# One transformer layer with three-branch attention, pooling branch and gated feed-forward

A Trainium2 kernel in Tile, and a series of changes to it. Each change is traced through the code, then its result is given.

The kernel keeps activations as high and low float32r halves in `hh` and `hl`, and `Ring` streams weights by DMA through `wr` and splits them in the same way, so that `mm3` sums three partial products in one PSUM bank. The first phase builds normalised, rotated keys (`KHL`), values (`V2`), queries (`QP`), compressed keys and values (`Kc`, `Vc`) and a pooled branch. The attention phase runs 32 units, one per head and uncompressed branch, with `Cmp` supplying the compressed branch: `scores` makes causal softmax rows, `values` transposes and multiplies them, and `fill` places gate projections behind chosen attention matmuls with `tc.issue_after`. The last phase mixes the branches, adds the residual, and runs a convolved, gated feed-forward block. The framework derives all waits from tile accesses, gives each tag a fixed number of slots, and stacks the pools in SBUF and PSUM.

## The kernel

This version passes the check below.

~~~python
import math
from contextlib import ExitStack
import ml_dtypes
import numpy as np
import concourse.bass as bass
import concourse.tile as tile
from concourse import mybir
from concourse._compat import with_exitstack
F32 = mybir.dt.float32
F32R = mybir.dt.float32r
BF16 = mybir.dt.bfloat16
AF = mybir.ActivationFunctionType
ALU = mybir.AluOpType
AX = mybir.AxisListType
PSUM = bass.MemoryType.PSUM
P = 128
S = 512
D = 1024
NB = S // P
KC = D // P
DH = 64
NH = 16
DFF = 2752
NFT = 43
NG = 22
EPS = 1e-6
NEG = -1e30
_PAR = [
    ("ident", 128), ("fn", 8), ("psc", 4), ("conv", NFT * 4), ("b1", 2), ("vrow", 1),
    ("cos", 128), ("sin", 128), ("nw", 256), ("pos", 32), ("icnt", 64),
]
_OFF = {}
_o = 0
for _n, _w in _PAR:
    _OFF[_n] = (_o, _w)
    _o += _w
NPAR = _o
NKEEP = _OFF["cos"][0]
PBASE = [0, 128, 384, 768]
TBASE = [0, 512, 1024, 896]
TGROUPS = ((0,), (1, 3), (2,))
NCAUS = 1280
PBB = 3
DEPTH = 1
NF1 = 8
NPRE = 2
SB = 3
SHORT = 0
PW = 1
RW = "tile"
ORD = 0
SQE = (0, 1, 0, 1, 0, 0, 1, 1)
TW = (0,) * 6
PIW = (1,) * 4
POW = (0,) * 4
HB = 6
KQ = 3
CW = 1
TAIL = 5
KCAST = (1, 0, 0, 0, 0, 0, 0, 0)
WARM = 15
WKN = {0: 1, 1: 3, 2: 2, 4: 2}
START = ((2, 2, 2, 2), (1, 1, 1, 1))
SS = (0, 0, 0, 0)
ST = (1, 1, 1)
@with_exitstack
def layer(ctx: ExitStack, tc: tile.TileContext, par, masks, xT, w_kva, w_tm, w_fm, w_pl, w_pbr,
          w_ab, w_o, w_up, w_dn, w_dl, cw1, cw2, outT):
    nc = tc.nc
    v, a, g, pe = nc.vector, nc.scalar, nc.gpsimd, nc.tensor
    cnt = [0]
    def nm(s):
        cnt[0] += 1
        return f"{s}{cnt[0]}"
    def pool(stack, name, **kw):
        return stack.enter_context(tc.tile_pool(name=name, bufs=1, **kw))
    def r32(ap):
        return ap.bitcast(F32)
    def split(hi, lo, src, scale=None, eng=None, cast=None):
        if scale is None:
            if cast is None:
                a.activation(hi, src, AF.Copy)
            else:
                cast.tensor_copy(hi, src)
            (eng or v).tensor_tensor(lo, src, r32(hi), ALU.subtract)
        else:
            a.activation(hi, src, AF.Copy, scale=scale)
            v.scalar_tensor_tensor(lo, src, scale, r32(hi), ALU.mult, ALU.subtract)
    def mm3(ps, pairs, first=True, last=True):
        n = len(pairs)
        for i, ((sh, sl), (mh_, ml_)) in enumerate(pairs):
            pe.matmul(ps, sh, mh_, start=first and i == 0, stop=False)
            pe.matmul(ps, sh, ml_, start=False, stop=False)
            pe.matmul(ps, sl, mh_, start=False, stop=last and i == n - 1)
    cp = pool(ctx, "cp")
    xp = pool(ctx, "xp")
    ypp = pool(ctx, "ypp")
    wr = pool(ctx, "wr")
    mix = ExitStack()
    qo = pool(mix, "qo")
    kvp = pool(mix, "kvp")
    psg = pool(ctx, "psg", space=PSUM)
    kv = ExitStack()
    pss = pool(kv, "pss", space=PSUM)
    pst = pool(kv, "pst", space=PSUM)
    pso = pool(kv, "pso", space=PSUM)
    preq = ExitStack()
    pp = pool(preq, "pp")
    pre = ExitStack()
    p1 = pool(pre, "p1", side="right")
    def bank(p, tag, name, bufs):
        return p.tile([P, S], F32, tag=tag, name=nm(name), bufs=bufs)
    bank_g = lambda n: bank(psg, "g", n, 2)
    bank_s = lambda n: bank(pss, "s", n, SB)
    bank_t = lambda n: bank(pst, "t", n, 5 - SB)
    bank_o = lambda n: bank(pso, "o", n, 1)
    if WARM:
        wu = p1.tile([P, 256], BF16, name="wu")
        v.memset(wu, 0.0)
        wps = bank_o("wu")
        for _ in range(WARM):
            pe.matmul(wps[:, :256], wu[:, :P], wu, start=True, stop=True)
    class Ring:
        def __init__(self, p, half, bufs):
            self.p, self.half, self.bufs = p, half, bufs
        def __call__(self, src, w, n, eng=None, cast=None):
            st = self.p.tile([P, 1024], F32, tag="st", name=nm("st"), bufs=self.bufs[0])
            nc.sync.dma_start(st[:, :n * w], src)
            out = []
            per = self.half // w
            for i in range(0, n, per):
                m = min(per, n - i)
                hi = self.p.tile([P, self.half], F32R, tag="hi", name=nm("hi"), bufs=self.bufs[1])
                lo = self.p.tile([P, self.half], F32R, tag="lo", name=nm("lo"), bufs=self.bufs[1])
                split(hi[:, :m * w], lo[:, :m * w], st[:, i * w:(i + m) * w], eng=eng, cast=cast)
                out += [(hi[:, j * w:(j + 1) * w], lo[:, j * w:(j + 1) * w]) for j in range(m)]
            return out
    ring = Ring(wr, 512, (2, 6))
    pk = cp.tile([P, NKEEP], F32, name="pk")
    pl_ = p1.tile([P, NPAR - NKEEP], F32, name="pl_")
    def pv(n):
        o, w = _OFF[n]
        return pk[:, o:o + w] if o < NKEEP else pl_[:, o - NKEEP:o - NKEEP + w]
    ident = pv("ident")
    fn, psc, b1 = pv("fn"), pv("psc"), pv("b1")
    conv = pv("conv").rearrange("p (t c) -> p t c", c=4)
    eps = cp.tile([P, 1], F32, name="eps")
    g.memset(eps, EPS)
    ones = cp.tile([P, P], F32R, name="ones")
    ones_f = p1.tile([P, P], F32, name="ones_f")
    g.memset(ones_f, 1.0)
    g.tensor_copy(ones, ones_f)
    rstd = cp.tile([P, NB], F32, name="rstd")
    nrstd = cp.tile([P, NB], F32, name="nrstd")
    rstdb = cp.tile([P, S], F32, name="rstdb")
    def norm_scales(ssum, rt, p, banks, bufs=6):
        sh = p.tile([P, S], F32R, tag="t2k", name=nm("sh"), bufs=bufs)
        sl = p.tile([P, S], F32R, tag="t2k", name=nm("sl"), bufs=bufs)
        split(sh, sl, ssum)
        ps = banks[0]("nsum")
        pe.matmul(ps, ones, sh, start=True, stop=False)
        pe.matmul(ps, ones, sl, start=False, stop=True)
        sr = p.tile([P, S], F32, tag="t2k", name=nm("sr"), bufs=bufs)
        a.activation(sr, ps, AF.Sqrt, bias=eps, scale=1.0 / D)
        tp = banks[1]("ntp")
        for b in range(NB):
            pe.transpose(tp[:, b * P:(b + 1) * P], sr[:, b * P:(b + 1) * P], ident)
        v.reciprocal(rt, tp.rearrange("p (b q) -> p b q", q=P)[:, :, 0])
        bp = banks[2]("nbp")
        for b in range(NB):
            pe.matmul(bp[:, b * P:(b + 1) * P], rt[:, b:b + 1].to_broadcast([P, P]), ident, start=True, stop=True)
        v.tensor_copy(rstdb, bp)
    def sq_add(ssum, src, k, p, eng, bufs=6):
        if k == 0:
            a.activation(ssum, src, AF.Square)
        else:
            sq = p.tile([P, S], F32, tag="t2k", name=nm("sq"), bufs=bufs)
            a.activation(sq, src, AF.Square)
            eng.tensor_tensor(ssum, ssum, sq, ALU.add)
    hh = [xp.tile([P, S], F32R, tag=f"hh{k}", name=f"hh{k}") for k in range(KC)]
    hl = [xp.tile([P, S], F32R, tag=f"hl{k}", name=f"hl{k}") for k in range(KC)]
    KHL = kvp.tile([P, 2, 2, 2, S], F32R, name="KHL")
    V2 = [[kvp.tile([P, 2, P], F32R, name=f"V2{b}{t}") for t in range(NB)] for b in range(2)]
    Kc = kvp.tile([P, 608], F32R, name="Kc")
    g.memset(r32(Kc), 0.0)
    Vc = kvp.tile([P, 2, P], F32R, name="Vc")
    gt = kvp.tile([P, NB, 48], F32, name="gt")
    ssum = p1.tile([P, S], F32, tag="t2k", name="ssum", bufs=6)
    kva = [bank_g("ka"), bank_g("ka"), bank_t("ka"), bank_t("ka")]
    wk = []
    for k in range(KC):
        if k == 0:
            xa = ypp.tile([P, KC + S], F32, tag="yp0", name="x0")
            nc.sync.dma_start(xa, xT[:, :KC + S])
            an, xs = xa[:, :KC], xa[:, KC:]
            an_ = p1.tile([P, KC], F32, name="an")
            v.tensor_copy(an_, an)
        else:
            xs = ypp.tile([P, S], F32, tag=f"yp{k}", name=f"x{k}")
            nc.sync.dma_start(xs, xT[:, KC + k * S:KC + (k + 1) * S])
        if k in WKN:
            nk = WKN[k]
            wk += ring(w_kva[:, len(wk) * 304:(len(wk) + nk) * 304], 304, nk, cast=KCAST[k] and v or None)
        if k == 3:
            nc.sync.dma_start(pk, par[:, :NKEEP])
        if k == KC - 1:
            nc.sync.dma_start(pl_, par[:, NKEEP:])
        split(hh[k], hl[k], xs, (an_ if k else an)[:, k:k + 1])
        sq_add(ssum, xs, k, p1, SQE[k] and v or g)
        for t in range(NB):
            tt = slice(t * P, (t + 1) * P)
            pe.matmul(kva[t][:, :304], hh[k][:, tt], wk[k][0], start=k == 0, stop=False)
            pe.matmul(kva[t][:, :304], hl[k][:, tt], wk[k][0], start=False, stop=False)
            pe.matmul(kva[t][:, :304], hh[k][:, tt], wk[k][1], start=False, stop=k == KC - 1)
    for t in range(NB):
        raw = ypp.tile([P, S], F32, tag=f"yp{t}", name=f"raw{t}")
        (a.copy if t % 2 else v.tensor_copy)(raw[:, :304], kva[t][:, :304])
        kva[t] = raw
    norm_scales(ssum, rstd, p1, (bank_o, bank_o, bank_o))
    v.tensor_scalar(nrstd, rstd, -1.0, None, ALU.mult)
    tabC, tabS = [None] * 4, [None] * 4
    nw = pv("nw").rearrange("p (s d) -> p s d", d=DH)
    wq = p1.tile([P, DH], F32, name="wq")
    g.tensor_scalar(wq, nw[:, 0], DH ** -0.5, None, ALU.mult)
    cos = pv("cos").rearrange("p (b d) -> p b d", d=32)
    sin = pv("sin").rearrange("p (b d) -> p b d", d=32)
    for i in (1, 2, 3, 0):
        tp_ = pp if i == 0 else p1
        C = tp_.tile([P, NB, DH], F32, name=f"C{i}")
        T = tp_.tile([P, NB, DH], F32, name=f"T{i}")
        w = wq if i == 0 else nw[:, i]
        wn = p1.tile([P, 32], F32, name=f"wn{i}")
        g.tensor_scalar(wn, w[:, 32:64], -1.0, None, ALU.mult)
        for h in range(2):
            wb = w[:, 32 * h:32 * h + 32].unsqueeze(1).to_broadcast([P, NB, 32])
            g.tensor_tensor(C[:, :, 32 * h:32 * h + 32], cos, wb, ALU.mult)
        g.tensor_tensor(T[:, :, 0:32], sin, wn.unsqueeze(1).to_broadcast([P, NB, 32]), ALU.mult)
        g.tensor_tensor(T[:, :, 32:64], sin, w[:, 0:32].unsqueeze(1).to_broadcast([P, NB, 32]), ALU.mult)
        tabC[i], tabS[i] = C, T
    mk = cp.tile([P, 2 * S], BF16, name="mk")
    nc.sync.dma_start(mk, masks)
    mcaus, mcmp = mk[:, :S], mk[:, S:]
    def head_norm_rope(ps, n, t, tab):
        def sc():
            return pp.tile([P, 4, DH], F32, tag="h1k", name=nm("h"), bufs=HB)
        x_, y_, z_ = sc(), sc(), sc()
        x_, y_, z_ = x_[:, :n], y_[:, :n], z_[:, :n]
        a.activation(x_, ps, AF.Copy, scale=rstd[:, t:t + 1])
        a.activation(y_, x_, AF.Square)
        ss = pp.tile([P, 4], F32, tag="hss", name=nm("hss"), bufs=4)
        v.tensor_reduce(ss[:, :n], y_, AX.X, ALU.add)
        a.activation(ss[:, :n], ss[:, :n], AF.Sqrt, bias=eps, scale=1.0 / DH)
        for h in range(2):
            s_, d_ = 32 * (1 - h), 32 * h
            g.tensor_tensor(z_[:, :, d_:d_ + 32], x_[:, :, s_:s_ + 32],
                            tabS[tab][:, t, d_:d_ + 32].unsqueeze(1).to_broadcast([P, n, 32]), ALU.mult)
        v.tensor_tensor(y_, x_, tabC[tab][:, t].unsqueeze(1).to_broadcast([P, n, DH]), ALU.mult)
        v.tensor_tensor(y_, y_, z_, ALU.add)
        rs = pp.tile([P, 4], F32, tag="hrs", name=nm("hrs"), bufs=4)
        v.reciprocal(rs[:, :n], ss[:, :n])
        v.tensor_tensor(y_, y_, rs[:, :n].unsqueeze(2).to_broadcast([P, n, DH]), ALU.mult)
        return y_
    def tok_gemm(ws, n):
        for t in range(NB):
            ps = bank_s("tg")
            tt = slice(t * P, (t + 1) * P)
            for k, (H, L) in enumerate(ws):
                pe.matmul(ps[:, :n], hh[k][:, tt], H, start=k == 0, stop=False)
                pe.matmul(ps[:, :n], hl[k][:, tt], H, start=False, stop=False)
                pe.matmul(ps[:, :n], hh[k][:, tt], L, start=False, stop=k == KC - 1)
            yield t, ps
    def tm_weights(i):
        return ring(w_tm[:, i, :1024], 256, 4, TW[i] and g) + ring(w_tm[:, i, 1024:], 256, 4, TW[i] and g)
    heads = lambda ap: ap.rearrange("p (h d) -> p h d", d=DH)
    kcd = [[p1.tile([P, 2, DH], F32, name=f"kcd{i}{t}") for t in range(NB)] for i in range(2)]
    for t, ps in enumerate(kva):
        kr = head_norm_rope(heads(ps[:, 0:128]), 2, t, 1)
        g.tensor_copy(kcd[0][t], kr[:, 0:2])
        a.activation(kcd[1][t], heads(ps[:, 128:256]), AF.Copy, scale=rstd[:, t:t + 1])
        a.activation(gt[:, t], ps[:, 256:304], AF.Copy, scale=nrstd[:, t:t + 1])
    def kv_group(b):
        for t, ps in tok_gemm(tm_weights(b), 256):
            vin = heads(ps[:, 128:256])
            vh = V2[b][t][:, :, 0:DH]
            a.activation(vh, vin, AF.Copy, scale=rstd[:, t:t + 1])
            v.scalar_tensor_tensor(V2[b][t][:, :, DH:P], vin, rstd[:, t:t + 1], r32(vh), ALU.mult, ALU.subtract)
            kr = head_norm_rope(heads(ps[:, 0:128]), 2, t, 2 + b)
            HL = pp.tile([P, 2, 2, 2, DH], F32R, tag="kq", name=nm("kd"), bufs=KQ)
            krb = kr[:, 0:2].unsqueeze(2).to_broadcast([P, 2, 2, DH])
            a.activation(HL[:, 0], krb, AF.Copy)
            v.tensor_tensor(HL[:, 1], krb, r32(HL[:, 0]), ALU.subtract)
            tp = bank_t("kt")
            for j in range(2):
                for G in range(2):
                    o = (2 * j + G) * P
                    pe.transpose(tp[:, o:o + P], r32(HL[:, j, G]).rearrange("p a d -> p (a d)"), ident)
            a.activation(KHL[:, b].rearrange("p j G s -> p (j G) s")[:, :, t * P:(t + 1) * P],
                         tp.rearrange("p (c q) -> p c q", q=P), AF.Copy)
    QP = [None] * 8
    def q_group(gq):
        qp = [qo.tile([P, 2, S], F32R, tag="qo", name=nm("qp"), bufs=8) for _ in range(2)]
        QP[2 * gq:2 * gq + 2] = qp
        for t, ps in tok_gemm(tm_weights(2 + gq), 256):
            qr = head_norm_rope(heads(ps[:, :256]), 4, t, 0)
            d2 = pp.tile([P, 4, 2, DH], F32R, tag="kq", name=nm("qd"), bufs=KQ)
            a.activation(d2[:, :, 0], qr, AF.Copy)
            v.tensor_tensor(d2[:, :, 1], qr, r32(d2[:, :, 0]), ALU.subtract)
            tp = bank_t("qt")
            for h in range(4):
                pe.transpose(tp[:, h * P:(h + 1) * P], r32(d2[:, h]).rearrange("p a d -> p (a d)"), ident)
            t4 = tp.rearrange("p (h q) -> p h q", q=P)
            tt = slice(t * P, (t + 1) * P)
            a.activation(qp[0][:, :, tt], t4[:, 0:2], AF.Copy)
            v.tensor_copy(qp[1][:, :, tt], t4[:, 2:4])
    def fm_tile(ws, ht, hl_):
        ps = bank_g("fm")
        mm3(ps, [(w, (ht[k], hl_[k])) for k, w in enumerate(ws)])
        return ps
    ypool = [None] * 8
    plh, pll = [None] * 4, [None] * 4
    pld = [None] * 4
    def t2k(n, dt=F32):
        return p1.tile([P, S], dt, tag="t2k", name=nm(n), bufs=6)
    def pool_in(gi):
        w = 2 << gi
        ps = fm_tile(ring(w_fm[gi], P, KC, PIW[gi] and g), hh, hl)
        u = t2k("pu")
        v.tensor_tensor(u, ps, rstdb, ALU.mult)
        cur = u
        for s_ in range(gi + 1):
            sh = 1 << s_
            nx = t2k("pa")
            g.tensor_copy(nx[:, :sh], cur[:, :sh])
            g.tensor_tensor(nx[:, sh:], cur[:, sh:], cur[:, :S - sh], ALU.add)
            cur = nx
        ic = pv("icnt")[:, 16 * gi:16 * gi + 16]
        g.tensor_tensor(cur[:, :16], cur[:, :16], ic, ALU.mult)
        v.scalar_tensor_tensor(u, cur, 1.0 / w, u, ALU.mult, ALU.subtract)
        pt_ = qo.tile([P, 2, S], F32R, tag="qo", name=nm("pli"), bufs=8)
        split(pt_[:, 0], pt_[:, 1], u)
        pld[gi] = pt_
    def pool_mix():
        st = t2k("plw")
        wl = [t2k("plw", F32R) for _ in range(2)]
        nc.sync.dma_start(st, w_pl)
        split(wl[0], wl[1], st)
        for gi in range(4):
            ps2 = bank_g("pl")
            sl = slice(gi * P, gi * P + P)
            mm3(ps2, [((wl[0][:, sl], wl[1][:, sl]), (pld[gi][:, 0], pld[gi][:, 1]))])
            pt_ = qo.tile([P, 2, S], F32R, tag="qo", name=nm("plo"), bufs=8)
            plh[gi], pll[gi] = pt_[:, 0], pt_[:, 1]
            split(plh[gi], pll[gi], ps2, psc[:, gi:gi + 1])
    def pool_out(c):
        ws = ring(w_pbr[c], P, 8, POW[c] and g)
        for j in range(2):
            ps = bank_g("pb")
            mm3(ps, [(ws[2 * k + j], (plh[k], pll[k])) for k in range(4)])
            yp = ypp.tile([P, S], F32, tag=f"yp{2 * c + j}", name=f"yp{2 * c + j}")
            a.activation(yp, ps, AF.Copy, scale=0.5)
            ypool[2 * c + j] = yp
    Xs = [None, None]
    cx = [None, None]
    def cmp_in(i):
        XX = p1.tile([P, 2, 3, 528], F32R, tag="X", name=nm("X"))
        Xs[i] = XX
        g.memset(r32(XX), 0.0)
        X = (XX[:, 0], XX[:, 1])
        split(X[0][:, 2, 0:32:2], X[1][:, 2, 0:32:2], pv("pos")[:, 16 * i:16 * i + 16])
        for G in range(2):
            tp = bank_t("ct")
            for t in range(NB):
                dup = p1.tile([P, 2, DH], F32, tag="dup", name=nm("dup"), bufs=3)
                g.tensor_copy(dup, kcd[i][t][:, G].unsqueeze(1).to_broadcast([P, 2, DH]))
                pe.transpose(tp[:, t * P:(t + 1) * P], dup.rearrange("p a d -> p (a d)"), ident)
            for lo_, dst, src in ((0, slice(0, S), slice(0, S)), (64, slice(0, S - 1), slice(1, S))):
                rr = slice(lo_, lo_ + 64)
                split(X[0][rr, G, dst], X[1][rr, G, dst], tp[rr, src])
    def cmp_hid(i):
        X = Xs[i]
        hp = bank_g("hp")
        hv = hp[:, :192].rearrange("p (j g n) -> p j g n", j=2, n=32)
        for c in range(2):
            for p_, (wh, wl) in enumerate(ring(cw1[i, :, c * 1024:(c + 1) * 1024], P, 8, CW and g)):
                q_ = 8 * c + p_
                mv = X[:, :, :, 2 * q_:2 * q_ + 497:16]
                pe.matmul(hv, wh, mv, start=q_ == 0, stop=False)
                pe.matmul(hv[:, 0], wl, mv[:, 0], start=False, stop=q_ == 15)
        hs = pp.tile([P, 96], F32, tag="hs", name=nm("hs"))
        v.tensor_copy(hs, hp[:, 96:192])
        v.tensor_tensor(hs, hs, hp[:, :96], ALU.add)
        bias = pp.tile([P, 1], F32, tag="cb", name=nm("cb"))
        v.tensor_tensor(bias, hs[:, 64:65], b1[:, i:i + 1], ALU.add)
        cx[i] = pp.tile([P, 64], F32, name=f"cx{i}")
        v.tensor_scalar(cx[i], hs[:, 0:64], bias, None, ALU.add)
    def cmp_out(i):
        x_ = cx[i]
        y_ = pp.tile([P, 64], F32, tag="cy", name=nm("cy"))
        v.tensor_tensor(y_, x_, x_, ALU.mult)
        v.tensor_scalar(y_, y_, 0.044715, 1.0, ALU.mult, ALU.add)
        v.tensor_tensor(y_, y_, x_, ALU.mult)
        a.activation(y_, y_, AF.Tanh, scale=math.sqrt(2.0 / math.pi))
        v.tensor_scalar(x_, x_, 0.5, None, ALU.mult)
        v.scalar_tensor_tensor(x_, y_, 1.0, x_, ALU.add, ALU.mult)
        w2 = pp.tile([P, 2, DH], F32, tag="w2", name=nm("w2"))
        nc.sync.dma_start(w2[:, 0], cw2[i])
        wd = [pp.tile([P, 2, DH], F32R, tag=f"w2d{j}", name=nm("w2d")) for j in range(2)]
        split(wd[0], wd[1], w2[:, 0:1].to_broadcast([P, 2, DH]))
        kp = bank_o("kp")
        if i == 0:
            hd = [pp.tile([P, 64], F32R, name=f"hd{j}") for j in range(2)]
            split(hd[0], hd[1], x_)
            mm3(kp[:, :64], [([t_.rearrange("p a d -> p (a d)") for t_ in wd], hd)])
            for G in range(2):
                o = 96 + 256 * G
                split(Kc[:, o:o + 32], Kc[:, o + 128:o + 160], kp[:, 32 * G:32 * G + 32])
        else:
            hd = [pp.tile([P, 2, 4, 32], F32R, name=f"hv{j}") for j in range(2)]
            xb = x_.rearrange("p (g n) -> p g n", n=32).unsqueeze(2).to_broadcast([P, 2, 4, 32])
            split(hd[0], hd[1], xb)
            for G in range(2):
                s2 = [t_[:, G].rearrange("p r n -> p (r n)") for t_ in hd]
                mm3(kp[:, G * DH:(G + 1) * DH], [(s2, (wd[0][:, 0], wd[1][:, 0]))])
            split(Vc[:, :, 0:DH], Vc[:, :, DH:P], heads(kp[:, :P]))
    def sig2(ps, z):
        v.tensor_tensor(z, ps, rstdb, ALU.mult)
        a.activation(z, z, AF.Tanh, scale=0.5)
        return z
    def f_g0(c, ps, p):
        z = sig2(ps, p.tile([P, S], F32, tag="zg", name=nm("zg")))
        v.scalar_tensor_tensor(ypool[c], z, 1.0, ypool[c], ALU.add, ALU.mult)
    kv_group(0)
    for gi in range(4):
        pool_in(gi)
    kv_group(1)
    cmp_in(0)
    q_group(0)
    pool_mix()
    q_group(1)
    cmp_hid(0)
    cmp_in(1)
    pool_out(0)
    pool_out(1)
    q_group(2)
    pool_out(2)
    pool_out(3)
    cmp_hid(1)
    pre.close()
    q_group(3)
    mid = ExitStack()
    mp = pool(mid, "mp", side="right")
    for c in range(NPRE):
        f_g0(c, fm_tile(ring(w_fm[4 + c], P, KC), hh, hl), mp)
    cmp_out(0)
    cmp_out(1)
    mid.close()
    gf = gt.rearrange("p b c -> p (b c)")
    a.activation(gf, gf, AF.Exp)
    v.tensor_scalar(gf, gf, 1.0, None, ALU.add)
    v.reciprocal(gf, gf)
    gth = gt.rearrange("p b (h c) -> p b h c", c=3)
    preq.close()
    sg = pool(mix, "sg")
    at = ExitStack()
    ap_ = pool(at, "ap", side="right", reuse_waits=RW)
    sg1 = [None] * 8
    def f_g1(c, ps, p):
        sg1[c] = sg.tile([P, S], F32, name=f"sg{c}")
        sig2(ps, sg1[c])
    PARTS = 8
    SLOTS = 2 * NH * (sum(SS) + sum(ST)) + sum(map(sum, START)) - (START[1][0] if len(START) > 1 else 0) - SHORT
    tiles = [(f_g0, c, 4 + c) for c in range(NPRE, 8)] + [(f_g1, c, 12 + c) for c in range(NF1)]
    fetched = {}
    def fetch(n):
        if n < len(tiles) and n not in fetched:
            fetched[n] = ring(w_fm[tiles[n][2]], P, KC, g if PW else None)
    slots, parts = [0], [0]
    def slot(n, after):
        for _ in range(n):
            slots[0] += 1
            fill(min(slots[0], SLOTS) * (len(tiles) * PARTS - TAIL) // SLOTS, after)
    def fill(upto, after):
        for p_ in range(parts[0], upto):
            parts[0] += 1
            t, part = divmod(p_, PARTS)
            with tc.issue_after(after.ins):
                if part == 0:
                    fetch(t)
                    fetched[t] = (fetched[t], bank_g("fm"))
                ws, ps = fetched[t]
                per = KC // PARTS
                ks = range(part * per, (part + 1) * per)
                mm3(ps, [(ws[k], (hh[k], hl[k])) for k in ks], first=part == 0, last=part == PARTS - 1)
            if part == 2:
                fetch(t + 1)
            if part == PARTS - 1:
                tiles[t][0](tiles[t][1], ps, ap_)
    class Cmp:
        def __init__(self, h0):
            self.h0 = h0
        def score(self):
            G = self.h0 // 8
            ps = bank_s("sc")
            for r in range(4):
                q_ = QP[(self.h0 + r) // 2][:, r % 2]
                for j in range(2):
                    o = 96 + 128 * (2 * G + j) - 32 * r
                    pe.matmul(ps, Kc[:, o:o + P], q_, start=r == 0 and j == 0, stop=r == 3 and j == 1)
            self.st = ap_.tile([P, S], F32, tag="ce", name=nm("cst"))
            v.tensor_tensor(self.st, ps, mcmp, ALU.add)
        def soft(self):
            tq = bank_s("scq")
            for i in range(NB):
                pe.transpose(tq[:, i * P:(i + 1) * P], self.st[:, i * P:(i + 1) * P], ident)
            s3 = tq.rearrange("p (b n) -> p b n", n=32)
            nm_ = ap_.tile([P, 16], F32, tag="cnm", name=nm("cnm"))
            v.tensor_reduce(nm_, s3, AX.X, ALU.max, negate=True)
            e = ap_.tile([P, 16, 32], F32, tag="ce", name=nm("ce"))
            v.tensor_tensor(e, s3, nm_.unsqueeze(2).to_broadcast([P, 16, 32]), ALU.add)
            a.activation(e, e, AF.Exp)
            sm = ap_.tile([P, NB, 4], F32, tag="csm", name=nm("csm"))
            v.tensor_reduce(sm.rearrange("p b h -> p (b h)"), e, AX.X, ALU.add)
            v.reciprocal(sm, sm)
            v.tensor_tensor(sm, sm, gth[:, :, self.h0:self.h0 + 4, 0], ALU.mult)
            v.tensor_scalar(sm[:, 0], sm[:, 0], pv("vrow"), None, ALU.mult)
            smb = sm.rearrange("p b h -> p (b h)").unsqueeze(2).to_broadcast([P, 16, 32])
            g.tensor_tensor(e, e, smb, ALU.mult)
            self.e = e
        def turn(self):
            tps = bank_t("pct")
            for i in range(NB):
                pe.transpose(tps[:, i * P:(i + 1) * P], self.e[:, 4 * i:4 * i + 4].rearrange("p h n -> p (h n)"), ident)
            self.out = [ap_.tile([P, S], F32R, tag=f"pc{j}", name=nm("pc")) for j in range(2)]
            split(self.out[0], self.out[1], tps)
    work = {}
    def scores(u):
        h, b = u // 2, u % 2
        G = h // 8
        if b == 0:
            for w in (u, u + 1):
                work[w] = (ap_.tile([P, NCAUS], F32, tag="pb", name=nm("pb"), bufs=PBB),
                           ap_.tile([P, NB], F32, tag="sm", name=nm("sm"), bufs=4),
                           ap_.tile([P, NB], F32, tag="nm", name=nm("nm"), bufs=4))
        pb, sm, nm_ = work[u]
        def soft(w, i, ps):
            n = (i + 1) * P
            pb, sm, nm_ = work[w]
            p_ = pb[:, PBASE[i]:PBASE[i] + n]
            v.tensor_tensor_reduce(p_, ps, mcaus[:, S - n:], -1.0, 3e38, ALU.add, ALU.min, nm_[:, i:i + 1])
            a.activation(p_, p_, AF.Exp, bias=nm_[:, i:i + 1], scale=-1.0, accum_out=sm[:, i:i + 1])
        for i in range(b, NB):
            n = (i + 1) * P
            ps = bank_s("ss")
            q_ = QP[h // 2][:, h % 2, i * P:(i + 1) * P]
            both = i == 0
            out = ps[:, :2 * n].rearrange("p (b s) -> p b s", b=2) if both else ps[:, :n]
            k_ = [KHL[:, :, j, G, :n] if both else KHL[:, b, j, G, :n] for j in range(2)]
            pe.matmul(out, q_, k_[0], start=True, stop=False)
            last = pe.matmul(out, q_, k_[1], start=False, stop=True)
            slot(SS[i] + (START[u][i] if u < len(START) else 0), last)
            if both:
                soft(u, i, ps[:, :n])
                soft(u + 1, i, ps[:, n:2 * n])
            else:
                soft(u, i, ps[:, :n])
        v.reciprocal(sm, sm)
        v.tensor_tensor(sm, sm, gth[:, :, h, 1 + b], ALU.mult)
        for i in range(NB):
            n = (i + 1) * P
            g.tensor_tensor(pb[:, PBASE[i]:PBASE[i] + n], pb[:, PBASE[i]:PBASE[i] + n],
                            sm[:, i:i + 1].to_broadcast([P, n]), ALU.mult)
        return pb
    oh, ol = [None] * 8, [None] * 8
    def values(u, pb, pc):
        h, b = u // 2, u % 2
        G, r = h // 8, h % 4
        ph = ap_.tile([P, NCAUS], F32R, tag="pth", name=nm("pth"), bufs=2)
        pl = ap_.tile([P, NCAUS], F32R, tag="ptl", name=nm("ptl"), bufs=2)
        if b == 0:
            cur["op"] = bank_o("op")
        op = cur["op"]
        for js in TGROUPS:
            tp = bank_t("tp")
            o = TBASE[js[0]]
            n = 0
            for j in js:
                for i in range(j, NB):
                    last = pe.transpose(tp[:, n:n + P], pb[:, PBASE[i] + j * P:PBASE[i] + (j + 1) * P], ident)
                    n += P
            slot(ST[TGROUPS.index(js)], last)
            split(ph[:, o:o + n], pl[:, o:o + n], tp[:, :n])
            for j in js:
                w = (NB - j) * P
                for part, pt_ in enumerate((ph, pl)):
                    pe.matmul(op[:, j * P:], V2[b][j][:, G], pt_[:, TBASE[j]:TBASE[j] + w],
                              start=b == 0 and j == 0 and part == 0, stop=False)
        if b == 0:
            return
        for part in range(2):
            last = pe.matmul(op, Vc[32 * r:32 * r + 32, G], pc.out[part][32 * r:32 * r + 32], start=False,
                             stop=part == 1)
        if u == NU - 1:
            fill(len(tiles) * PARTS, last)
        if h % 2 == 0:
            cur["of"] = ap_.tile([P, S], F32, tag="of", name=nm("of"))
        of = cur["of"]
        rr = slice(64 * (h % 2), 64 * (h % 2) + 64)
        a.activation(of[rr], op[:64], AF.Copy)
        v.tensor_tensor(of[rr], op[64:128], of[rr], ALU.add)
        if h % 2:
            ot = qo.tile([P, 2, S], F32R, tag="qo", name=nm("oT"), bufs=8)
            oh[h // 2], ol[h // 2] = ot[:, 0], ot[:, 1]
            split(oh[h // 2], ol[h // 2], of)
    cur = {}
    NU = 2 * NH
    pcs = [Cmp(4 * q_) for q_ in range(4)]
    fetch(0)
    pbs = [None] * NU
    for u in range(NU + DEPTH):
        if u == ORD:
            pcs[0].score()
            pcs[0].soft()
        if u < NU:
            pbs[u] = scores(u)
        if u == max(ORD, DEPTH - 1):
            pcs[0].turn()
        w = u - DEPTH
        if w >= 0:
            values(w, pbs[w], pcs[w // 8])
            nq = w // 8 + 1
            if nq < 4:
                if w % 8 == 4:
                    pcs[nq].score()
                elif w % 8 == 5:
                    pcs[nq].soft()
                elif w % 8 == 7:
                    pcs[nq].turn()
    at.close()
    kv.close()
    post = ExitStack()
    pq = pool(post, "pq", side="right")
    psm = pool(ctx, "psm", space=PSUM)
    mh = [pq.tile([P, S], F32R, name=f"mh{c}") for c in range(8)]
    ml = [pq.tile([P, S], F32R, name=f"ml{c}") for c in range(8)]
    def fm2(src, ht, hl_):
        ps = bank(psm, "m", "fm", 6)
        mm3(ps, [(w, (ht[k], hl_[k])) for k, w in enumerate(ring(src, P, KC))])
        return ps
    for c in range(8):
        if c < NF1:
            z = sg1[c]
        else:
            z = sig2(fm2(w_fm[12 + c], hh, hl), pq.tile([P, S], F32, tag="zg", name=nm("zg"), bufs=2))
        ya = fm2(w_ab[c], oh, ol)
        v.scalar_tensor_tensor(z, z, 1.0, ya, ALU.add, ALU.mult)
        v.scalar_tensor_tensor(z, z, 0.5, ypool[c], ALU.mult, ALU.add)
        split(mh[c], ml[c], z)
    x1 = [ypp.tile([P, S], F32, tag=f"yp{c}", name=f"x1_{c}") for c in range(8)]
    h2h = [xp.tile([P, S], F32R, tag=f"hh{k}", name=f"h2h{k}") for k in range(KC)]
    h2l = [xp.tile([P, S], F32R, tag=f"hl{k}", name=f"h2l{k}") for k in range(KC)]
    ssum = pq.tile([P, S], F32, name="ssum2")
    rt2 = cp.tile([P, NB], F32, name="rt2")
    for c in range(8):
        nc.sync.dma_start(x1[c], xT[:, KC + c * S:KC + (c + 1) * S])
    for c in range(8):
        ps = fm2(w_o[c], mh, ml)
        v.tensor_tensor(x1[c], ps, x1[c], ALU.add)
        split(h2h[c], h2l[c], x1[c], fn[:, c:c + 1])
        sq_add(ssum, x1[c], c, pq, g, 4)
    norm_scales(ssum, rt2, pq, (bank_g, bank_g, bank_g), 4)
    post.close()
    mix.close()
    fp = pool(ctx, "fp")
    gh = [fp.tile([P, S], F32R, name=f"gh{j}") for j in range(NG - 1)]
    gl = [fp.tile([P, S], F32R, name=f"gl{j}") for j in range(NG - 1)]
    gs = fp.tile([P, S], F32R, name="gs")
    def conv_tile(t):
        ps = fm2(w_up[t], h2h, h2l)
        u = fp.tile([P, S], F32, tag="u", name=nm("u"), bufs=2)
        v.tensor_tensor(u, ps, rstdb, ALU.mult)
        c = fp.tile([P, S], F32, tag="c", name=nm("c"), bufs=3)
        a.activation(c, u, AF.Identity, bias=conv[:, t, 3:4], scale=conv[:, t, 2:3])
        v.scalar_tensor_tensor(c[:, 1:], u[:, :S - 1], conv[:, t, 1:2], c[:, 1:], ALU.mult, ALU.add)
        v.scalar_tensor_tensor(c[:, 2:], u[:, :S - 2], conv[:, t, 0:1], c[:, 2:], ALU.mult, ALU.add)
        return c
    for j in range(NG):
        if j == 0:
            c = conv_tile(0)
            rows = 64
            cv = fp.tile([P, S], F32, tag="c", name=nm("cv"), bufs=3)
            a.activation(cv[:64], c[64:128], AF.Copy)
            cg = c
        else:
            cg = conv_tile(2 * j - 1)
            cv = conv_tile(2 * j)
            rows = P
        a.activation(cg[:rows], cg[:rows], AF.Silu)
        v.tensor_tensor(cg[:rows], cg[:rows], cv[:rows], ALU.mult)
        if j == 0:
            split(gs[:64], gs[64:], cg[:64])
        else:
            split(gh[j - 1], gl[j - 1], cg)
    wlh = fp.tile([P, 1024], F32R, name="wlh")
    wll = fp.tile([P, 1024], F32R, name="wll")
    wls = wr.tile([P, 1024], F32, tag="st", name="wls", bufs=ring.bufs[0])
    for h in range(2):
        nc.sync.dma_start(wls[64 * h:64 * h + 64], w_dl)
    split(wlh, wll, wls)
    for c in range(8):
        sl = slice(c * P, (c + 1) * P)
        cols = [slice(0, S)] if c < 7 else [slice(h * S // 2, (h + 1) * S // 2) for h in range(2)]
        banks = [bank(psm, "m", "dn", 6) for _ in cols]
        ws = []
        for q_ in range(3):
            ws += ring(w_dn[c, :, q_ * 896:(q_ + 1) * 896], P, 7)
            if q_ < 2:
                for ps, cs in zip(banks, cols):
                    mm3(ps[:, cs], [(ws[k], (gh[k][:, cs], gl[k][:, cs])) for k in range(7 * q_, 7 * q_ + 7)],
                        first=q_ == 0, last=False)
        for ps, cs in zip(banks, cols):
            mm3(ps[:, cs], [(ws[k], (gh[k][:, cs], gl[k][:, cs])) for k in range(14, 21)], first=False, last=False)
            pe.matmul(ps[:, cs], wlh[:, sl], gs[:, cs], start=False, stop=False)
            pe.matmul(ps[:, cs], wll[:64, sl], gs[:64, cs], start=False, stop=True)
            o = fp.tile([P, S], F32, tag="o", name=nm("o"), bufs=2)
            v.tensor_tensor(o[:, cs], ps[:, cs], x1[c][:, cs], ALU.add)
            nc.sync.dma_start(outT[sl, cs], o[:, cs])
def _tables():
    t = np.arange(S)
    half = DH // 2
    fr = (np.float32(10000.0) ** (-np.arange(half, dtype=np.float32) / np.float32(half))).astype(np.float32)
    ang = (t.astype(np.float32)[:, None] * fr[None, :]).astype(np.float32)
    blk = lambda m: m.reshape(NB, P, -1).transpose(1, 0, 2).reshape(P, -1).astype(np.float32)
    q = np.arange(P)
    icnt = np.ones((4, 16), np.float32)
    for gi in range(4):
        w = 2 << gi
        icnt[gi] = w / np.minimum(np.arange(16) + 1, w)
    return {
        "ident": np.eye(P, dtype=np.float32),
        "cos": blk(np.cos(ang.astype(np.float64))),
        "sin": blk(np.sin(ang.astype(np.float64))),
        "icnt": np.broadcast_to(icnt.reshape(1, 64), (P, 64)),
        "vrow": (q >= 31).astype(np.float32)[:, None],
    }
def _masks():
    q, t, n = np.arange(P), np.arange(S), np.arange(32)
    md = np.where(q[None, :] <= q[:, None], 0.0, NEG)
    mc = np.where((n[:, None] * 16 + 31 <= t[None, :]) & (n < 31)[:, None], 0.0, NEG)
    return np.concatenate([np.zeros((P, S - P)), md, np.tile(mc, (4, 1))], axis=1).astype(ml_dtypes.bfloat16)
def _layout(inp):
    f = {k: np.asarray(x) for k, x in inp.items()}
    one = lambda n: f[n][0]
    def kmaj(w):
        n = w.shape[1]
        return w.reshape(-1, P, n).transpose(1, 0, 2).reshape(P, -1)
    def tiles(w, n=P):
        return np.stack([kmaj(w[:, c:c + n]) for c in range(0, w.shape[1], n)])
    par = _tables()
    nw = np.concatenate([one("q_norm_w")[None], one("k_norm_w")]).reshape(1, 256)
    par["nw"] = np.broadcast_to(nw, (P, 256))
    par["fn"] = one("ffn_norm_w").reshape(KC, P).T
    par["psc"] = one("pool_scale").reshape(4, P).T
    par["b1"] = one("cmp_b1").T
    par["pos"] = one("cmp_pos").reshape(2, 16, P).transpose(2, 0, 1).reshape(P, 32)
    cols = [np.r_[2688:2752, 5440:5504]]
    for j in range(21):
        cols += [np.arange(j * P, (j + 1) * P), DFF + np.arange(j * P, (j + 1) * P)]
    cols = np.concatenate(cols)
    cw = np.concatenate([one("conv_w"), one("conv_b")[None]])[:, cols]
    par["conv"] = cw.reshape(4, NFT, P).transpose(2, 1, 0).reshape(P, -1)
    par = np.concatenate([np.asarray(par[n], np.float32).reshape(P, w) for n, w in _PAR], axis=1)
    w_in = one("w_in")
    dn = one("w_down")
    d = {
        "par": par,
        "masks": _masks(),
        "xT": np.concatenate([one("attn_norm_w").reshape(KC, P).T, kmaj(f["x"][0].T)], axis=1),
        "w_kva": kmaj(np.concatenate([w_in[:, 1536:1792], w_in[:, 2304:2352]], axis=1)),
        "w_tm": np.stack([kmaj(w_in[:, c:c + 256]) for c in (1792, 2048, 512, 768, 1024, 1280)], axis=1),
        "w_fm": tiles(np.concatenate([w_in[:, 0:512], w_in[:, 2352:4400]], axis=1)),
        "w_pl": one("pool_w").transpose(1, 0, 2).reshape(P, 512),
        "w_pbr": tiles(one("w_pool_br"), 256),
        "w_ab": tiles(one("w_attn_br")),
        "w_o": tiles(one("w_o")),
        "w_up": tiles(one("w_up")[:, cols]),
        "w_dn": tiles(dn[:2688]),
        "w_dl": dn[2688:],
        "cw1": np.stack([kmaj(w) for w in one("cmp_w1")]),
        "cw2": one("cmp_w2"),
    }
    return {k: np.ascontiguousarray(x) for k, x in d.items()}
def kernel(**inputs):
    import concourse.bacc as bacc
    from concourse.bass_utils import run_bass_kernel_spmd
    arrays = {f"in_{k}": x for k, x in _layout(inputs).items()}
    nc = bacc.Bacc("TRN2", target_bir_lowering=False, num_devices=1)
    args = [nc.dram_tensor(n, x.shape, mybir.dt.from_np(x.dtype), kind="ExternalInput").ap()
            for n, x in arrays.items()]
    out = nc.dram_tensor("out_0", (D, S), F32, kind="ExternalOutput").ap()
    with tile.TileContext(nc, schedule_with_timeline_sim=True) as tc:
        layer(tc, *args, out)
    r = run_bass_kernel_spmd(nc, [arrays], core_ids=[0])
    return np.ascontiguousarray(r.results[0]["out_0"].T)[None]
~~~

## The check

Each version is built for the chip and then run in the instruction-level simulator with its race detector on. The run must end, and the outputs must be finite and agree with the reference within bounds. A version can fail by a data race (a PSUM bank conflict among them), a semaphore race, a deadlock, NaN or inf, wrong values, a read of memory that it has not written, or a refusal by the build. The simulator fills memory that was never written with NaN and refuses most reads of bytes that still belong to an earlier tile. Tile gives a tile its slot at its first write; tiles of one tag take their slots in the order in which the code first writes them, while other ready work may be reordered; a deadlock over slots is found when the kernel is built.

## Change 1, to the kernel above

~~~diff
--- before.py
+++ after.py
@@ -122,7 +122,7 @@
             pe.matmul(wps[:, :256], wu[:, :P], wu, start=True, stop=True)
     class Ring:
         def __init__(self, p, half, bufs):
-            self.p, self.half, self.bufs = p, half, bufs
+            self.p, self.half, self.bufs, self.n = p, half, bufs, 0
         def __call__(self, src, w, n, eng=None, cast=None):
             st = self.p.tile([P, 1024], F32, tag="st", name=nm("st"), bufs=self.bufs[0])
             nc.sync.dma_start(st[:, :n * w], src)
@@ -130,7 +130,7 @@
             per = self.half // w
             for i in range(0, n, per):
                 m = min(per, n - i)
-                hi = self.p.tile([P, self.half], F32R, tag="hi", name=nm("hi"), bufs=self.bufs[1])
+                hi = self.p.tile([P, self.half + 8], F32R, tag="hi", name=nm("hi"), bufs=self.bufs[1])
                 lo = self.p.tile([P, self.half], F32R, tag="lo", name=nm("lo"), bufs=self.bufs[1])
                 split(hi[:, :m * w], lo[:, :m * w], st[:, i * w:(i + m) * w], eng=eng, cast=cast)
                 out += [(hi[:, j * w:(j + 1) * w], lo[:, j * w:(j + 1) * w]) for j in range(m)]
@@ -177,8 +177,13 @@
             sq = p.tile([P, S], F32, tag="t2k", name=nm("sq"), bufs=bufs)
             a.activation(sq, src, AF.Square)
             eng.tensor_tensor(ssum, ssum, sq, ALU.add)
-    hh = [xp.tile([P, S], F32R, tag=f"hh{k}", name=f"hh{k}") for k in range(KC)]
-    hl = [xp.tile([P, S], F32R, tag=f"hl{k}", name=f"hl{k}") for k in range(KC)]
+    def placed(n, k):
+        if n == "hl":
+            return xp.tile([P, S], F32R, tag=f"{n}{k}", name=f"{n}{k}")
+        o = 4 * (k // 4)
+        return xp.tile([P, S + 8], F32R, tag=f"{n}{k}", name=f"{n}{k}")[:, o:o + S]
+    hh = [placed("hh", k) for k in range(KC)]
+    hl = [placed("hl", k) for k in range(KC)]
     KHL = kvp.tile([P, 2, 2, 2, S], F32R, name="KHL")
     V2 = [[kvp.tile([P, 2, P], F32R, name=f"V2{b}{t}") for t in range(NB)] for b in range(2)]
     Kc = kvp.tile([P, 608], F32R, name="Kc")
@@ -656,8 +661,8 @@
         v.scalar_tensor_tensor(z, z, 0.5, ypool[c], ALU.mult, ALU.add)
         split(mh[c], ml[c], z)
     x1 = [ypp.tile([P, S], F32, tag=f"yp{c}", name=f"x1_{c}") for c in range(8)]
-    h2h = [xp.tile([P, S], F32R, tag=f"hh{k}", name=f"h2h{k}") for k in range(KC)]
-    h2l = [xp.tile([P, S], F32R, tag=f"hl{k}", name=f"h2l{k}") for k in range(KC)]
+    h2h = [placed("hh", k) for k in range(KC)]
+    h2l = [placed("hl", k) for k in range(KC)]
     ssum = pq.tile([P, S], F32, name="ssum2")
     rt2 = cp.tile([P, NB], F32, name="rt2")
     for c in range(8):
~~~

The change widens the `hi` ring tiles and the `hh` tiles by eight columns, starts `hh` data at a column offset chosen by `k`, and makes `h2h` and `h2l` through the same helper `placed`. Two things are to be checked: whether the enlarged `wr` and `xp` pools fit SBUF beside every other open pool, and whether `h2h` and `h2l` are first written only after the last reads of `hh` and `hl`.

When `ap` opens, seven SBUF pools are open, counted with tiles padded to 32 bytes per partition: `cp` 6,016, `xp` 32,768, `ypp` 16,416, `wr` 32,768, `qo` 32,768, `kvp` 28,800 and `sg` 16,384. Six `hi` slots grow by 32 bytes each and eight `hh` tags by 32, so the seven come to 166,368. `ap` needs 46,464. The sum is 212,832, and the Trainium skill's page "SBUF — State Buffer" leaves 208 KiB, which is 212,992. Earlier, `pp` and `p1` in place of `sg` and `ap` make 210,848. The pools fit.

`h2h` and `h2l` take the single-slot tags of `hh` and `hl`, and a slot is freed only after every accessor of its earlier tile. The last readers are the matmuls of `fill`; `fill(len(tiles) * PARTS, last)` issues the remainder of its 112 parts before `at.close()`. With `NF1 = 8`, `c < NF1` always holds, so the mixing loop reads neither. `split(h2h[c], h2l[c], x1[c], fn[:, c:c + 1])` comes later, and no reader waits for it. The views end at column 516 of 520.

Verdict: it passes the check.

Result: the version passed the check.

## Change 2, to the kernel above

This one passes the check and is taken as given; a later change starts from it.

~~~diff
--- before.py
+++ after.py
@@ -240,7 +240,7 @@
     mk = cp.tile([P, 2 * S], BF16, name="mk")
     nc.sync.dma_start(mk, masks)
     mcaus, mcmp = mk[:, :S], mk[:, S:]
-    def head_norm_rope(ps, n, t, tab):
+    def head_norm_rope(ps, n, t, tab, out=None):
         def sc():
             return pp.tile([P, 4, DH], F32, tag="h1k", name=nm("h"), bufs=HB)
         x_, y_, z_ = sc(), sc(), sc()
@@ -258,8 +258,12 @@
         v.tensor_tensor(y_, y_, z_, ALU.add)
         rs = pp.tile([P, 4], F32, tag="hrs", name=nm("hrs"), bufs=4)
         v.reciprocal(rs[:, :n], ss[:, :n])
-        v.tensor_tensor(y_, y_, rs[:, :n].unsqueeze(2).to_broadcast([P, n, DH]), ALU.mult)
-        return y_
+        rb = rs[:, :n].unsqueeze(2).to_broadcast([P, n, DH])
+        if out is None:
+            v.tensor_tensor(y_, y_, rb, ALU.mult)
+            return y_
+        o, form = out
+        v.tensor_tensor(o, form(y_), form(rb), ALU.mult)
     def tok_gemm(ws, n):
         for t in range(NB):
             ps = bank_s("tg")
~~~

## Change 3, on top of change 1

~~~diff
--- before.py
+++ after.py
@@ -122,7 +122,7 @@
             pe.matmul(wps[:, :256], wu[:, :P], wu, start=True, stop=True)
     class Ring:
         def __init__(self, p, half, bufs):
-            self.p, self.half, self.bufs, self.n = p, half, bufs, 0
+            self.p, self.half, self.bufs = p, half, bufs
         def __call__(self, src, w, n, eng=None, cast=None):
             st = self.p.tile([P, 1024], F32, tag="st", name=nm("st"), bufs=self.bufs[0])
             nc.sync.dma_start(st[:, :n * w], src)
@@ -130,7 +130,7 @@
             per = self.half // w
             for i in range(0, n, per):
                 m = min(per, n - i)
-                hi = self.p.tile([P, self.half + 8], F32R, tag="hi", name=nm("hi"), bufs=self.bufs[1])
+                hi = self.p.tile([P, self.half], F32R, tag="hi", name=nm("hi"), bufs=self.bufs[1])
                 lo = self.p.tile([P, self.half], F32R, tag="lo", name=nm("lo"), bufs=self.bufs[1])
                 split(hi[:, :m * w], lo[:, :m * w], st[:, i * w:(i + m) * w], eng=eng, cast=cast)
                 out += [(hi[:, j * w:(j + 1) * w], lo[:, j * w:(j + 1) * w]) for j in range(m)]
@@ -661,8 +661,8 @@
         v.scalar_tensor_tensor(z, z, 0.5, ypool[c], ALU.mult, ALU.add)
         split(mh[c], ml[c], z)
     x1 = [ypp.tile([P, S], F32, tag=f"yp{c}", name=f"x1_{c}") for c in range(8)]
-    h2h = [placed("hh", k) for k in range(KC)]
-    h2l = [placed("hl", k) for k in range(KC)]
+    h2h = [xp.tile([P, S], F32R, tag=f"hh{k}", name=f"h2h{k}") for k in range(KC)]
+    h2l = [xp.tile([P, S], F32R, tag=f"hl{k}", name=f"h2l{k}") for k in range(KC)]
     ssum = pq.tile([P, S], F32, name="ssum2")
     rt2 = cp.tile([P, NB], F32, name="rt2")
     for c in range(8):
~~~

The change returns the `hi` ring tiles to `self.half` columns, drops the counter `self.n`, and allocates `h2h` and `h2l` as plain `[P, S]` tiles while `hh` stays widened and offset. Two things are to be checked: whether a `[P, S]` `h2h` tile can share a tag with the wider `hh` tile, and whether its first write waits for every read of the offset `hh` view.

A tag's slot is sized to its largest tile. For `hh0` to `hh7` that is 520 columns, 2,080 bytes, and the plain `h2h` tile needs 2,048 of them. It uses bytes 0 to 2,047 of the slot; `split(h2h[c], h2l[c], x1[c], fn[:, c:c + 1])` writes all 512 columns before `fm2` reads them, and nothing reads the spare bytes. With `hi` back at 512 columns, `wr` is 32,768 bytes and `xp` 33,024, so the pools open beside `ap` hold 166,176. Adding 46,464 for `ap` gives 212,640, under the usable space of about 212,800. The sharing is sound and fits.

`hh[k]` is the view `[:, o:o + S]` of its tile, so each read through it counts as an access of that tile, and its slot is released only after all of them. Those reads are in `split`, the `kva` matmuls, `tok_gemm`, `fm_tile` and `fill`, all issued before `at.close()`. The `h2h` write also needs `w_o` sums over `mh`, which come from `z = sg1[c]`, a result of `fill`. No read of `hh` needs `h2h`, so the wait closes no circle. `self.n` had no reader.

Verdict: it passes the check.

Result: the version passed the check.

## Change 4, on top of change 1

~~~diff
--- before.py
+++ after.py
@@ -122,7 +122,7 @@
             pe.matmul(wps[:, :256], wu[:, :P], wu, start=True, stop=True)
     class Ring:
         def __init__(self, p, half, bufs):
-            self.p, self.half, self.bufs, self.n = p, half, bufs, 0
+            self.p, self.half, self.bufs = p, half, bufs
         def __call__(self, src, w, n, eng=None, cast=None):
             st = self.p.tile([P, 1024], F32, tag="st", name=nm("st"), bufs=self.bufs[0])
             nc.sync.dma_start(st[:, :n * w], src)
@@ -131,7 +131,7 @@
             for i in range(0, n, per):
                 m = min(per, n - i)
                 hi = self.p.tile([P, self.half + 8], F32R, tag="hi", name=nm("hi"), bufs=self.bufs[1])
-                lo = self.p.tile([P, self.half], F32R, tag="lo", name=nm("lo"), bufs=self.bufs[1])
+                lo = self.p.tile([P, self.half + 8], F32R, tag="lo", name=nm("lo"), bufs=self.bufs[1])
                 split(hi[:, :m * w], lo[:, :m * w], st[:, i * w:(i + m) * w], eng=eng, cast=cast)
                 out += [(hi[:, j * w:(j + 1) * w], lo[:, j * w:(j + 1) * w]) for j in range(m)]
             return out
~~~

The change widens the `lo` ring tiles by eight columns to match `hi`, and removes the unused counter `self.n`. Two things are to be checked: whether the six larger `lo` slots leave `wr` and every pool open beside it within SBUF, and whether all uses of `hi` and `lo` stay inside the `m * w` columns that `split` writes.

A `lo` tile goes from 2,048 to 2,080 bytes per partition, in six slots. `wr` becomes 8,192 for `st` plus 24,960 for `hi` and `lo`, 33,152 in all. With `cp` 6,016, `xp` 33,024, `ypp` 16,416, `qo` 32,768, `kvp` 28,800 and `sg` 16,384, the pools open when `ap` is opened hold 166,560.

`ap` itself needs 15,360 for `pb`, 20,480 for `pth` and `ptl`, 4,096 for the two `pc` tiles, 6,144 for `zg`, `ce` and `of`, and 384 for the small ones: 46,464. The total is 213,024. The Trainium skill's page "SBUF — State Buffer" leaves 208 KiB, 212,992 bytes. The printed tiles alone exceed that by 32. The earlier peak with `pp` and `p1` is 211,040 and fits, so `ap` is the first pool without room.

The second place holds: `per` is 1, 2 or 4 for widths 304, 256 and 128, so `m * w` is at most 512 and every slice in `out` stays inside it. The build has no place for `ap`.

Verdict: the build refuses it.

Result: the version was refused by the build.

~~~text
ValueError: Not enough space for pool "ap" with 45.375 kb per partition, max_allocated=0 in MemoryType.SB. There was 45.1875 kb per partition left
  Pool allocated at kernel.py:76
  line 806, in kernel: layer(tc, *args, out)
~~~

## Change 5, on top of change 1

~~~diff
--- before.py
+++ after.py
@@ -122,7 +122,7 @@
             pe.matmul(wps[:, :256], wu[:, :P], wu, start=True, stop=True)
     class Ring:
         def __init__(self, p, half, bufs):
-            self.p, self.half, self.bufs, self.n = p, half, bufs, 0
+            self.p, self.half, self.bufs = p, half, bufs
         def __call__(self, src, w, n, eng=None, cast=None):
             st = self.p.tile([P, 1024], F32, tag="st", name=nm("st"), bufs=self.bufs[0])
             nc.sync.dma_start(st[:, :n * w], src)
@@ -131,7 +131,7 @@
             for i in range(0, n, per):
                 m = min(per, n - i)
                 hi = self.p.tile([P, self.half + 8], F32R, tag="hi", name=nm("hi"), bufs=self.bufs[1])
-                lo = self.p.tile([P, self.half], F32R, tag="lo", name=nm("lo"), bufs=self.bufs[1])
+                lo = self.p.tile([P, self.half + 8], F32R, tag="lo", name=nm("lo"), bufs=self.bufs[1])
                 split(hi[:, :m * w], lo[:, :m * w], st[:, i * w:(i + m) * w], eng=eng, cast=cast)
                 out += [(hi[:, j * w:(j + 1) * w], lo[:, j * w:(j + 1) * w]) for j in range(m)]
             return out
@@ -178,8 +178,6 @@
             a.activation(sq, src, AF.Square)
             eng.tensor_tensor(ssum, ssum, sq, ALU.add)
     def placed(n, k):
-        if n == "hl":
-            return xp.tile([P, S], F32R, tag=f"{n}{k}", name=f"{n}{k}")
         o = 4 * (k // 4)
         return xp.tile([P, S + 8], F32R, tag=f"{n}{k}", name=f"{n}{k}")[:, o:o + S]
     hh = [placed("hh", k) for k in range(KC)]
~~~

The change widens the `lo` ring tiles by eight columns and lets `placed` give the `hl` and `h2l` tiles the same extra columns and offset as `hh`. Two things are to be checked: whether the larger `wr` and `xp` pools fit SBUF at the point where the most pools are open, and whether every access to `hl` and `h2l` goes through the view that `placed` returns.

Both ring tags now have 2,080-byte tiles in six slots each, so `wr` is 8,192 + 24,960 = 33,152 bytes per partition. All sixteen `xp` tags have 520 columns, so `xp` is 33,280. When `pp` and `p1` are open, the total is 211,296, below the usable space of about 212,800, so that phase fits.

Those two pools then close, and `sg` and `ap` open. `cp` 6,016, `xp` 33,280, `ypp` 16,416, `wr` 33,152, `qo` 32,768, `kvp` 28,800 and `sg` 16,384 make 166,816. `ap` holds three `pb` tiles of 5,120, two each of `pth` and `ptl` at 5,120, and 10,624 of other tiles: 46,464. Together that is 213,280, which is 288 bytes more than the 208 KiB that remain after the DMA scratch.

The views are in order. `hl` and `h2l` are lists of what `placed` returns, `hl[k][:, tt]`, `hl_[k]` and `h2l[c]` all index those lists, and the last column used is 516 of 520. The fault is space: `ap` cannot be placed, and the build stops there.

Verdict: the build refuses it.

Result: the version was refused by the build.

~~~text
ValueError: Not enough space for pool "ap" with 45.375 kb per partition, max_allocated=0 in MemoryType.SB. There was 44.9375 kb per partition left
  Pool allocated at kernel.py:76
  line 804, in kernel: layer(tc, *args, out)
~~~

## Change 6, on top of change 2

~~~diff
--- before.py
+++ after.py
@@ -288,18 +288,14 @@
             vh = V2[b][t][:, :, 0:DH]
             a.activation(vh, vin, AF.Copy, scale=rstd[:, t:t + 1])
             v.scalar_tensor_tensor(V2[b][t][:, :, DH:P], vin, rstd[:, t:t + 1], r32(vh), ALU.mult, ALU.subtract)
-            kr = head_norm_rope(heads(ps[:, 0:128]), 2, t, 2 + b)
-            HL = pp.tile([P, 2, 2, 2, DH], F32R, tag="kq", name=nm("kd"), bufs=KQ)
-            krb = kr[:, 0:2].unsqueeze(2).to_broadcast([P, 2, 2, DH])
-            a.activation(HL[:, 0], krb, AF.Copy)
-            v.tensor_tensor(HL[:, 1], krb, r32(HL[:, 0]), ALU.subtract)
+            k2 = pp.tile([P, 2, 2, DH], F32, tag="kq", name=nm("kd"), bufs=KQ)
+            head_norm_rope(heads(ps[:, 0:128]), 2, t, 2 + b,
+                           (k2, lambda x: x.unsqueeze(2).to_broadcast([P, 2, 2, DH])))
             tp = bank_t("kt")
-            for j in range(2):
-                for G in range(2):
-                    o = (2 * j + G) * P
-                    pe.transpose(tp[:, o:o + P], r32(HL[:, j, G]).rearrange("p a d -> p (a d)"), ident)
-            a.activation(KHL[:, b].rearrange("p j G s -> p (j G) s")[:, :, t * P:(t + 1) * P],
-                         tp.rearrange("p (c q) -> p c q", q=P), AF.Copy)
+            for G in range(2):
+                pe.transpose(tp[:, G * P:(G + 1) * P], k2[:, G].rearrange("p a d -> p (a d)"), ident)
+            tt = slice(t * P, (t + 1) * P)
+            split(KHL[:, b, 0, :, tt], KHL[:, b, 1, :, tt], tp[:, :2 * P].rearrange("p (G q) -> p G q", q=P))
     QP = [None] * 8
     def q_group(gq):
         qp = [qo.tile([P, 2, S], F32R, tag="qo", name=nm("qp"), bufs=8) for _ in range(2)]
@@ -366,37 +362,48 @@
     Xs = [None, None]
     cx = [None, None]
     def cmp_in(i):
-        XX = p1.tile([P, 2, 3, 528], F32R, tag="X", name=nm("X"))
+        XX = p1.tile([P, 16, 2, 2, 32], F32R, tag="X", name=nm("X"))
         Xs[i] = XX
-        g.memset(r32(XX), 0.0)
-        X = (XX[:, 0], XX[:, 1])
-        split(X[0][:, 2, 0:32:2], X[1][:, 2, 0:32:2], pv("pos")[:, 16 * i:16 * i + 16])
+        X = (XX[:, :, 0], XX[:, :, 1])
+        g.memset(r32(XX[:, :, :, 1, 31:32]), 0.0)
+        split(X[0][:, :, 0, 31], X[1][:, :, 0, 31], pv("pos")[:, 16 * i:16 * i + 16])
         for G in range(2):
             tp = bank_t("ct")
             for t in range(NB):
                 dup = p1.tile([P, 2, DH], F32, tag="dup", name=nm("dup"), bufs=3)
                 g.tensor_copy(dup, kcd[i][t][:, G].unsqueeze(1).to_broadcast([P, 2, DH]))
                 pe.transpose(tp[:, t * P:(t + 1) * P], dup.rearrange("p a d -> p (a d)"), ident)
-            for lo_, dst, src in ((0, slice(0, S), slice(0, S)), (64, slice(0, S - 1), slice(1, S))):
+            for lo_ in (0, 64):
                 rr = slice(lo_, lo_ + 64)
-                split(X[0][rr, G, dst], X[1][rr, G, dst], tp[rr, src])
+                for c in range(2):
+                    src = tp[rr].rearrange("p (n f b) -> p f n b", f=8, b=2)[:, :, c:c + 31, lo_ // 64]
+                    split(X[0][rr, 8 * c:8 * c + 8, G, :31], X[1][rr, 8 * c:8 * c + 8, G, :31], src)
     def cmp_hid(i):
         X = Xs[i]
         hp = bank_g("hp")
-        hv = hp[:, :192].rearrange("p (j g n) -> p j g n", j=2, n=32)
+        hv = hp[:, :256].rearrange("p (j h) -> p j h", j=2)
         for c in range(2):
-            for p_, (wh, wl) in enumerate(ring(cw1[i, :, c * 1024:(c + 1) * 1024], P, 8, CW and g)):
-                q_ = 8 * c + p_
-                mv = X[:, :, :, 2 * q_:2 * q_ + 497:16]
-                pe.matmul(hv, wh, mv, start=q_ == 0, stop=False)
-                pe.matmul(hv[:, 0], wl, mv[:, 0], start=False, stop=q_ == 15)
-        hs = pp.tile([P, 96], F32, tag="hs", name=nm("hs"))
-        v.tensor_copy(hs, hp[:, 96:192])
-        v.tensor_tensor(hs, hs, hp[:, :96], ALU.add)
+            st = wr.tile([P, 1024], F32, tag="st", name=nm("st"), bufs=ring.bufs[0])
+            nc.sync.dma_start(st, cw1[i, :, c * 1024:(c + 1) * 1024])
+            for p_ in range(4):
+                tag = ("hi", "lo")[p_ % 2]
+                w = wr.tile([P, 2, 2, P], F32R, tag=tag, name=nm(tag), bufs=ring.bufs[1])
+                split(w[:, 0], w[:, 1], st[:, 256 * p_:256 * p_ + 256].rearrange("p (b h) -> p b h", b=2),
+                      eng=CW and g)
+                for b in range(2):
+                    q_ = 8 * c + 2 * p_ + b
+                    pe.matmul(hv, X[:, q_].rearrange("p j g n -> p (j g n)"), w[:, :, b],
+                              start=q_ == 0, stop=q_ == 15)
+        hs = pp.tile([64, P], F32, tag="hs", name=nm("hs"))
+        a.activation(hs, hp[:64, :P], AF.Copy)
+        v.tensor_tensor(hs, hp[:64, P:256], hs, ALU.add)
+        v.tensor_tensor(hs, hp[64:128, :P], hs, ALU.add)
+        ht = bank_g("ht")
+        pe.transpose(ht[:, :64], hs, ident[:64, :64])
         bias = pp.tile([P, 1], F32, tag="cb", name=nm("cb"))
-        v.tensor_tensor(bias, hs[:, 64:65], b1[:, i:i + 1], ALU.add)
+        v.tensor_tensor(bias, ht[:, 31:32], b1[:, i:i + 1], ALU.add)
         cx[i] = pp.tile([P, 64], F32, name=f"cx{i}")
-        v.tensor_scalar(cx[i], hs[:, 0:64], bias, None, ALU.add)
+        v.tensor_scalar(cx[i], ht[:, :64], bias, None, ALU.add)
     def cmp_out(i):
         x_ = cx[i]
         y_ = pp.tile([P, 64], F32, tag="cy", name=nm("cy"))
~~~

The change transposes keys before splitting them into `KHL`, repacks `X` by weight block in `cmp_in`, and makes `X` the stationary operand in `cmp_hid`, with a transpose of the sum. Two things are to be checked: whether every element of `X` that `cmp_hid` reads is written with the right token or position value, and whether the blocks of `hp` added into `hs` are the three intended products.

`XX` is indexed by weight block, half, group and column. The rearrangement numbers tokens as 16n + 2f + b, and `c:c + 31` sends them to block 8c + f, columns 0 to 30. Block `q_`, column n therefore holds token 16n + 2`q_` in rows 0 to 63 and the next token in rows 64 to 127, which is what the stride-16 slice picked. Column 31 holds the position value in group 0 and zero in group 1. Every element that `cmp_hid` reads is written. Compressed block 31 is no real block, and `(n < 31)` masks it.

`X[:, q_]` is stationary, so `hp` rows 0 to 63 belong to its high half and rows 64 to 127 to its low half; columns split at 128 by weight half. The three blocks put into `hs` are high by high, high by low and low by high, summed over 16 matmuls of one group. After the transpose, column 31 gives `bias`.

In `kv_group`, `k2` duplicates each key; transposing and then splitting element by element fills the same `KHL` layout.

Verdict: it passes the check.

Result: the version passed the check.

## Change 7, on top of change 6

~~~diff
--- before.py
+++ after.py
@@ -288,30 +288,38 @@
             vh = V2[b][t][:, :, 0:DH]
             a.activation(vh, vin, AF.Copy, scale=rstd[:, t:t + 1])
             v.scalar_tensor_tensor(V2[b][t][:, :, DH:P], vin, rstd[:, t:t + 1], r32(vh), ALU.mult, ALU.subtract)
-            k2 = pp.tile([P, 2, 2, DH], F32, tag="kq", name=nm("kd"), bufs=KQ)
-            head_norm_rope(heads(ps[:, 0:128]), 2, t, 2 + b,
-                           (k2, lambda x: x.unsqueeze(2).to_broadcast([P, 2, 2, DH])))
+            kr = head_norm_rope(heads(ps[:, 0:128]), 2, t, 2 + b)
+            HL = pp.tile([P, 2, 2, 2, DH], F32R, tag="kq", name=nm("kd"), bufs=KQ)
+            krb = kr[:, 0:2].unsqueeze(2).to_broadcast([P, 2, 2, DH])
+            a.activation(HL[:, 0], krb, AF.Copy)
+            v.tensor_tensor(HL[:, 1], krb, r32(HL[:, 0]), ALU.subtract)
             tp = bank_t("kt")
-            for G in range(2):
-                pe.transpose(tp[:, G * P:(G + 1) * P], k2[:, G].rearrange("p a d -> p (a d)"), ident)
-            tt = slice(t * P, (t + 1) * P)
-            split(KHL[:, b, 0, :, tt], KHL[:, b, 1, :, tt], tp[:, :2 * P].rearrange("p (G q) -> p G q", q=P))
+            for j in range(2):
+                for G in range(2):
+                    o = (2 * j + G) * P
+                    pe.transpose(tp[:, o:o + P], r32(HL[:, j, G]).rearrange("p a d -> p (a d)"), ident)
+            a.activation(KHL[:, b].rearrange("p j G s -> p (j G) s")[:, :, t * P:(t + 1) * P],
+                         tp.rearrange("p (c q) -> p c q", q=P), AF.Copy)
     QP = [None] * 8
     def q_group(gq):
         qp = [qo.tile([P, 2, S], F32R, tag="qo", name=nm("qp"), bufs=8) for _ in range(2)]
         QP[2 * gq:2 * gq + 2] = qp
         for t, ps in tok_gemm(tm_weights(2 + gq), 256):
-            qr = head_norm_rope(heads(ps[:, :256]), 4, t, 0)
-            d2 = pp.tile([P, 4, 2, DH], F32R, tag="kq", name=nm("qd"), bufs=KQ)
-            a.activation(d2[:, :, 0], qr, AF.Copy)
-            v.tensor_tensor(d2[:, :, 1], qr, r32(d2[:, :, 0]), ALU.subtract)
-            tp = bank_t("qt")
-            for h in range(4):
-                pe.transpose(tp[:, h * P:(h + 1) * P], r32(d2[:, h]).rearrange("p a d -> p (a d)"), ident)
-            t4 = tp.rearrange("p (h q) -> p h q", q=P)
-            tt = slice(t * P, (t + 1) * P)
-            a.activation(qp[0][:, :, tt], t4[:, 0:2], AF.Copy)
-            v.tensor_copy(qp[1][:, :, tt], t4[:, 2:4])
+            q2 = pp.tile([P, 2, 2, DH], F32, tag="kq", name=nm("qd"), bufs=KQ)
+            head_norm_rope(heads(ps[:, :256]), 4, t, 0,
+                           (q2.rearrange("p b a d -> p a b d"),
+                            lambda x: x.rearrange("p (a b) d -> p a b d", b=2)))
+            if t % 2 == 0:
+                tp = bank_t("qt").rearrange("p (b q) -> p b q", b=2)
+            o = t % 2 * P
+            for b in range(2):
+                pe.transpose(tp[:, b, o:o + P], q2[:, b].rearrange("p a d -> p (a d)"), ident)
+            if t % 2:
+                tt = slice((t - 1) * P, (t + 1) * P)
+                for a_ in range(2):
+                    rh, rl = slice(64 * a_, 64 * a_ + 64), slice(64 - 64 * a_, 128 - 64 * a_)
+                    a.activation(qp[a_][rh, :, tt], tp[rh], AF.Copy)
+                    v.tensor_tensor(qp[a_][rl, :, tt], tp[rh], r32(qp[a_][rh, :, tt]), ALU.subtract)
     def fm_tile(ws, ht, hl_):
         ps = bank_g("fm")
         mm3(ps, [(w, (ht[k], hl_[k])) for k, w in enumerate(ws)])
~~~

The change restores splitting keys before their transpose in `kv_group`, and makes `q_group` transpose unsplit queries in pairs of token blocks and split them from PSUM. Two things are to be checked: whether the `q2` axes and the row slices `rh` and `rl` put each head's halves where the scores expect them, and whether `HL` and `q2`, of different sizes and dtypes, can share the tag `kq`.

`q2` is `[P, 2, 2, DH]` in the order b, a, d, and `form` splits head 2a + b into a and b. `q2[:, b]` therefore transposes to head b in rows 0 to 63 and head 2 + b in rows 64 to 127. `rh` picks the rows of `a_`; the rounded copy lands there and the residue in `rl`, the other 64 rows, so all 128 rows of `qp[a_]` are written for both b and, over two passes, all 512 tokens. `QP[h // 2][:, h % 2]` finds head 4`gq` + 2`a_` + b. `HL[:, j, G]` and `wd` duplicate keys, so `KHL` and `Kc` have equal halves and either row order gives the same sum.

`HL` takes 2,048 bytes and `q2` 1,024; a `kq` slot is sized to the larger, the size that `d2` already required. There are three slots. Each tile is read only by its own transposes or its own split, which wait for no later `kq` tile, so the slots always come free. The final multiply writes all 256 elements of `q2`, and nothing reads beyond them.

Verdict: it passes the check.

Result: the version passed the check.
